# A change to a kernel

A Trainium2 kernel in Tile for eight cores. Each change is traced through the code before it is run; then its result is given, and at the end why.

## The inputs

From the reference program:

~~~python
D_MODEL = 1024
BATCH = 1
SEQ = 128
DEPTH = 1
DEC_BATCH = 1
DEC_SEQ = 128
PAST_LEN = 128
GRID_W = 64
D_MIX = D_MODEL
CONV_CH = D_MIX // 2
RWKV_DIM = D_MIX - CONV_CH
HEAD_DIM = 64
RWKV_HEADS = RWKV_DIM // HEAD_DIM
CONV_WIDTH = 31
DECAY_LORA = 64
ICLR_LORA = 64
GATE_LORA = 128
N_EXPERTS = 32
TOP_K = 4
D_FF = D_MODEL
SWIGLU_LIMIT = 7.0
SWIGLU_ALPHA = 1.702
ROUTE_BLOCK = 128
RMS_EPS = 1e-6
LN_EPS = 1e-5
GN_EPS = 64e-5
N_MOD = 6
IN_COLS = 2 * CONV_CH + 3 * RWKV_DIM
kernel_name = 'hybrid_conv_rwkv7_moe_diffusion_step'
~~~

## The kernel

This version passes the check below. Parts that the changes do not touch are left out, as marked.

~~~python
import numpy as np
import ml_dtypes
import concourse.bass as bass
import concourse.tile as tile
from concourse import mybir
F32 = mybir.dt.float32
BF = mybir.dt.bfloat16
AF = mybir.ActivationFunctionType
OP = mybir.AluOpType
ALL = ("core_a", "core_b", "hbm")
GROUPS = [list(range(8))]
CAP = 96
NPASS = (256 + CAP - 1) // CAP
DECAY = float(np.exp(-0.5))
def input_shard_spec():
    return {
        "state_wkv_fwd": (None, None, ALL, None, None),
        "state_wkv_bwd": (None, None, ALL, None, None),
        "conv_w": (None, None, ALL),
        "conv_b": (None, ALL),
        "rw_w0": (None, None, ALL),
        "rw_w2": (None, None, None, ALL),
# ... lines 23 to 30 left out
        "w_gu": (None, ALL, None, None),
        "b_gu": (None, ALL, None),
        "w_down": (None, ALL, None, None),
        "b_down": (None, ALL, None),
    }
def kernel(tc, ins, outs):
    nc = tc.nc
    V, S, G, T = nc.vector, nc.scalar, nc.gpsimd, nc.tensor
    nc.scalar.preload_act_table_set("natural_log_exp_and_others")
    p = np.arange(128)
    ident = (p[:, None] == p[None, :])
    u_s, u_i = p[:, None] < p[None, :], p[:, None] <= p[None, :]
    l_s, l_i = p[:, None] > p[None, :], p[:, None] >= p[None, :]
    id64 = (p[:, None] % 64) == np.arange(64)[None, :]
    sel0 = (p[:, None] % 16) == np.arange(32)[None, :]
    sel1 = (p[:, None] % 16 + 16) == np.arange(32)[None, :]
    hb = (p[:, None] % 32) == (np.arange(64)[None, :] % 32)
    bo64 = (p[:, None] // 64) == (p[None, :] // 64)
    fwd = (p < 64)
    cols = np.stack([np.where(fwd, 1.0, -1.0), np.where(fwd, 0.0, 1.0), np.where(fwd, -1.0, 0.0)], 1)
    iota = np.broadcast_to(np.arange(128)[None, :], (128, 128))
    parts = [("ident", ident), ("us", u_s), ("ui", u_i), ("ls", l_s), ("li", l_i), ("id64", id64),
             ("sel0", sel0), ("sel1", sel1), ("hb", hb), ("bo64", bo64), ("iota", iota), ("cols", cols)]
    off, blob = {}, []
    o = 0
    for n, a in parts:
        off[n] = (o, o + a.shape[1])
        o += a.shape[1]
        blob.append(a.astype(np.float32))
    ncst = o + (o % 2)
    blob = np.concatenate(blob + [np.zeros((128, ncst - o), np.float32)], 1).astype(ml_dtypes.bfloat16)
    cst_d = nc.inline_tensor(blob, name="cst")
    pid_sp = nc.sync.partition_id()
    pid_v = nc.vector.partition_id()
    pe = tc.sbuf_pool(name="pe", bufs=1)
    P = pe.__enter__()
    gu_t = [P.tile([128, 8, 2048], BF, name=f"gu{e}") for e in range(2)]
    dn_t = [P.tile([128, 8, 1024], BF, name=f"dn{e}") for e in range(2)]
    cst = P.tile([128, ncst], BF, name="cst")
    pay = P.tile([32, 1024], BF, name="pay")
    payg = P.tile([32, 32], BF, name="payg")
    allpay = P.tile([128, 2, 1024], BF, name="allpay")
    allg = P.tile([128, 2, 32], BF, name="allg")
    x1r = P.tile([64, 512], F32, name="x1r")
    ggr = P.tile([64, 512], F32, name="ggr")
    identf = P.tile([128, 128], F32, name="identf")
    onesf = P.tile([128, 128], F32, name="onesf")
    meanf = P.tile([128, 128], F32, name="meanf")
    hbf = P.tile([128, 64], F32, name="hbf")
    bgT = P.tile([128, 64], F32, name="bgT")
    bdn = P.tile([4, 1024], BF, name="bdn")
    epst = P.tile([128, 4], F32, name="epst")
    def C(n):
        return cst[:, off[n][0]:off[n][1]]
# ... lines 85 to 89 left out
    W = tp.__enter__()
    psp = tc.psum_pool(name="psA", bufs=8)
    PS = psp.__enter__()
    cnt = [0]
    def after(a, b, sync=True):
        tc.add_manual_dep(a.ins, b.ins.name, mybir.DependencyInfo(
            mybir.DependencyClass.Sync if sync else mybir.DependencyClass.NoSync, mybir.DependencyReason.DATA), reason="order")
    def ps(shape, dt=F32):
        cnt[0] += 1
        return PS.tile(shape, dt, name=f"ps{cnt[0]}", tag="ps", bufs=6)
    def px(shape, dt=F32):
        cnt[0] += 1
        return PS.tile(shape, dt, name=f"px{cnt[0]}", tag="px", bufs=2)
    def w(name, shape, dt=F32, **k):
        return W.tile(shape, dt, name=name, **k)
    def vec(name, tag):
        return W.tile([128, 256], F32, name=name, tag=tag)
    dma = nc.sync.dma_start
    ada_v = ins["ada_w"][0].rearrange("(k p) n -> p k n", p=128)
    win_v = ins["w_in"][0].rearrange("(k p) (j c) -> p k j c", p=128, j=5)
    wts = P.tile([128, 8, 704], BF, name="wts", tag="g2a")
    lora = wts[:, :, 0:384].rearrange("p k (i n) -> p k i n", i=3)
    wpr = wts[:, :, 384:704].rearrange("p k (i n) -> p k i n", i=5)
    early = P.tile([128, 8192], BF, name="early", tag="g2b")
    xr_t = early[:, 0:2048].rearrange("p (q n) -> p q n", q=2)
    adaA = early[:, 2048:4096].rearrange("p (k n) -> p k n", k=8)
    adaB = early[:, 4096:8192].rearrange("p (k n) -> p k n", k=8)
    crow = w("crow", [16, 128], BF)
    rowsA = w("rowsA", [56, 128], BF)
    R_KK, R_KA, R_W0, R_A0, R_RK, R_CB, R_CW, R_POST, R_FFN, R_PFF, R_LG, R_LB = 0, 1, 2, 3, 4, 5, 6, 37, 45, 53, 61, 69
    NR1, NR2 = 37, 77
    rows = w("rows", [NR2, 128], BF)
    rows2 = w("rows2", [40, 128], BF)
    w2b = w("w2b", [128, 2, 64], BF)
    g2b = w("g2b", [128, 64], BF)
    gnr = w("gnr", [128, 2, 64], BF)
# ... lines 126 to 128 left out
    bgr = w("bgr", [64, 128], BF)
    xo = w("xo", [32, 1024], BF)
    G.memset(rows2[:], 0.0)
    dma(out=crow[0:8, :], in_=ins["c_ctx"].rearrange("(k p) -> k p", p=128))
    dma(out=crow[8:16, :], in_=ins["c"][0].rearrange("(k p) -> k p", p=128))
    dma(out=cst[:], in_=cst_d[:])
    dma(out=adaA, in_=ada_v[:, :, bass.ds(pid_sp * 256, 256)])
    dma(out=rowsA[0:48, :], in_=ins["ada_b"][0].rearrange("(k p) -> k p", p=128))
    dma(out=rowsA[48:56, :], in_=ins["pre_mix_g"][0].rearrange("(k p) -> k p", p=128))
    for q, n in enumerate(("x_prompt", "x_sample")):
        dma(out=xr_t[:, q, :], in_=ins[n][0])
    for d in range(2):
        dma(out=lora[:, :, 0, d * 64:(d + 1) * 64], in_=ins["rw_w1"][0, d].rearrange("(k p) n -> p k n", p=128))
        dma(out=lora[:, :, 1, d * 64:(d + 1) * 64], in_=ins["rw_a1"][0, d].rearrange("(k p) n -> p k n", p=128))
    def wload(sl):
        dma(out=wpr[:, :, sl, :], in_=win_v[:, :, sl, bass.ds(pid_sp * 64, 64)])
    def dup(ap):
        return ap.unsqueeze(1).broadcast_to([ap.shape[0], 2, 64])
    def row2(r, n=1):
        return rows[r:r + n, :].rearrange("r (h c) -> r h c", h=2)
    dma(out=row2(R_KK), in_=dup(ins["rw_k_k"][0:1, :]))
    dma(out=row2(R_KA), in_=dup(ins["rw_k_a"][0:1, :]))
    dma(out=rows[R_W0:R_W0 + 1, :], in_=ins["rw_w0"][0].rearrange("h c -> (h c)").unsqueeze(0))
    dma(out=rows[R_A0:R_A0 + 1, :], in_=ins["rw_a0"][0].rearrange("h c -> (h c)").unsqueeze(0))
    wload(3)
    wload(2)
    dma(out=row2(R_RK), in_=dup(ins["rw_r_k"][0]))
    dma(out=row2(R_CB), in_=dup(ins["conv_b"][0:1, :]))
    dma(out=row2(R_CW, 31), in_=dup(ins["conv_w"][0]))
    dma(out=w2b[:, 0, :], in_=ins["rw_w2"][0].rearrange("h i c -> (h i) c"))
    dma(out=w2b[:, 1, :], in_=ins["rw_a2"][0].rearrange("h i c -> (h i) c"))
# ... lines 160 to 162 left out
    dma(out=lora[:, :, 2, :], in_=ins["rw_g1"][0].rearrange("(k p) n -> p k n", p=128))
    dma(out=s0r[:, 0, :], in_=ins["state_wkv_fwd"][0, 0, 0])
    dma(out=s0r[:, 1, :], in_=ins["state_wkv_bwd"][0, 0, 0])
    dma(out=g2b[:], in_=ins["rw_g2"][0])
    def load_gu(e, t, ks=range(8), k0=0, cols=1024):
        return [dma(out=t[:, k - k0, c:c + cols], in_=ins["w_gu"][0, e, k * 128:(k + 1) * 128, c:c + cols])
                for k in ks for c in range(0, 2048, cols)]
    def load_dn(e, t, cols=1024):
        return [dma(out=t[:, k, c:c + cols], in_=ins["w_down"][0, e, k * 128:(k + 1) * 128, c:c + cols])
                for k in range(8) for c in range(0, 1024, cols)]
    for k in range(0, 8, 2):
        dma(out=adaB[:, k:k + 2], in_=ada_v[:, k:k + 2, bass.ds(pid_sp * 512 + 2048, 512)])
    dma(out=gnr[:, 0, :], in_=ins["rw_gn_g"][0:1, :].partition_broadcast(128))
    dma(out=gnr[:, 1, :], in_=ins["rw_gn_b"][0:1, :].partition_broadcast(128))
    load_gu(0, gu_t[0], range(0, 2))
    dma(out=rows2[24:32, 0:64], in_=ins["conv_ln_g"][0].rearrange("(k p) -> k p", p=64))
    dma(out=rows2[32:40, 0:64], in_=ins["conv_ln_b"][0].rearrange("(k p) -> k p", p=64))
    for r, n in ((0, "post_mix_g"), (8, "pre_ffn_g"), (16, "post_ffn_g")):
        dma(out=rows2[r:r + 8, :], in_=ins[n][0].rearrange("(k p) -> k p", p=128))
    load_gu(0, gu_t[0], range(2, 8))
    dma(out=rtw[:], in_=ins["router_w"][0].rearrange("(k p) n -> p k n", p=128))
    dma(out=rtb[:], in_=ins["router_b"][0:1, :].partition_broadcast(32))
    for q, n in enumerate(("x_prompt", "x_sample")):
        dma(out=xo[q * 16:q * 16 + 16, :], in_=ins[n][0, bass.ds(pid_sp * 16, 16), :])
    V.memset(onesf[:], 1.0)
    V.memset(meanf[:], 1.0 / 1024)
    V.tensor_copy(identf[:], C("ident"))
    pc = ps([128, 16], BF)
    T.transpose(pc[:], crow[:], C("ident")[0:16, 0:16])
    cT = w("cT", [128, 16])
    V.tensor_copy(cT[:], pc[:])
    ce = w("ce", [128, 16])
    S.activation(ce[:], cT[:], AF.Exp, scale=-1.0)
    V.tensor_scalar(ce[:], ce[:], 1.0, None, OP.add)
    V.reciprocal(ce[:], ce[:])
# ... lines 198 to 201 left out
    V.tensor_tensor(cs[:, :, 2:4], cTv, cs[:, :, 0:2], OP.subtract)
    def mods(ada, nj, name):
        pm = px([128, nj, 4])
        for j in range(nj):
            for k in range(8):
                T.matmul(pm[:, j, :], ada[:, k, j * 128:(j + 1) * 128], cs[:, k, :], start=(k == 0), stop=(k == 7))
        mo = w(name, [128, nj, 2])
        t = w(name + "t", [128, nj, 2])
        S.copy(t[:], pm[:, :, 0:2])
        V.tensor_tensor(mo[:], t[:], pm[:, :, 2:4], OP.add)
        return mo
    def gather(dst, src, pattern, stream):
        with tc.collective(replica_groups=GROUPS, shared_outs=[dst], sems=1, stream=stream) as cc:
            (recv,) = cc.sems
            cc.remote_dma_broadcast_einops(dst, src, remote_sem=recv, repeat=pattern)
            cc.wait_inc(recv, 16, acquire=[dst])
    def a2a(dst, src, pattern, stream):
        with tc.collective(replica_groups=GROUPS, shared_outs=[dst], sems=1, stream=stream) as cc:
            (recv,) = cc.sems
            cc.remote_dma_broadcast_einops(dst, src, remote_sem=recv, rearrange=pattern)
            cc.wait_inc(recv, 16, acquire=[dst])
# ... lines 223 to 227 left out
    fvA = w("fvA", [128, 56])
# ... lines 229 to 244 left out
            V.tensor_scalar(dg[:, a, q, :], C("ident"), rsp[:, a, q:q + 1], None, OP.mult)
# ... lines 246 to 268 left out
    fv = w("fv", [128, NR2])
    fvc = V.tensor_copy(fv[:, 0:NR1], prow2[:])
    after(fvc, last_ht, False)
    def col(r):
        return fv[:, r:r + 1]
# ... lines 274 to 282 left out
    g2f = w("g2f", [128, 64])
# ... lines 284 to 302 left out
    cdg = w("cdg", [128, 31, 64], BF)
# ... lines 304 to 307 left out
    G.tensor_copy(hbf[:], C("hb"))
    def proj_multi(lhss):
        pp = [ps([128, 256]) for _ in lhss]
        for k in range(8):
            for a in range(2):
                for i, lhs in enumerate(lhss):
                    T.matmul(pp[i][:], lhs(k), hT[:, a, k, :], start=(k == 0 and a == 0), stop=(k == 7 and a == 1))
        return pp
# ... lines 316 to 327 left out
    T.matmul(p_a[:], w2f[:, 1, :], ta[:], start=True, stop=True)
    def sigmoid(out, in_, nbias, tmp=None):
        t = out if tmp is None else tmp
        if nbias is None:
            S.activation(t, in_, AF.Exp, scale=-1.0)
        else:
            S.activation(t, in_, AF.Exp, scale=-1.0, bias=nbias)
        S.activation(t, t, AF.Ln, bias=1.0)
        S.activation(out, t, AF.Exp, scale=-1.0)
# ... lines 337 to 348 left out
    V.tensor_scalar(kk[:], kf[:], col(R_KK), None, OP.mult)
    kk2 = vec("kk2", "vH")
    V.tensor_tensor(kk2[:], kk[:], kk[:], OP.mult)
    p_kn = ps([128, 256])
    T.matmul(p_kn[:], bo64f[:], kk2[:], start=True, stop=True)
    V.tensor_scalar(kk2[:], p_kn[:], 1e-24, None, OP.max)
    S.activation(kk2[:], kk2[:], AF.Ln)
    S.activation(kk2[:], kk2[:], AF.Exp, scale=-0.5)
    V.tensor_tensor(kk[:], kk[:], kk2[:], OP.mult)
    p_v = ps([128, 2, 64])
    for q in range(2):
        for k in range(8):
            for a in range(2):
                T.matmul(p_v[:, q, :], hT[:, a, k, q * 128:(q + 1) * 128], wpr[:, k, 4, :],
                         start=(k == 0 and a == 0), stop=(k == 7 and a == 1))
    vt = w("vt", [128, 2, 64])
    S.copy(vt[:], p_v[:])
    p_c, p_g = proj_multi([lambda k: wts[:, k, 384:384 + 128], lambda k: lora[:, k, 2, :]])
    pcs = vec("pcs", "vN")
    S.copy(pcs[:], p_c[:])
    sg = vec("sg", "vO")
    S.copy(sg[:], p_g[:])
    cl = vec("cl", "vA")
    ones1 = onesf[:]
    for q in range(2):
        qs = slice(q * 128, (q + 1) * 128)
        V.tensor_tensor_scan(cl[:, qs], ones1, lw[:, qs], 0.0, OP.mult, OP.add)
    tot = cl[:].rearrange("p (q t) -> p q t", q=2)[:, :, 127]
    nht = w("nht", [128, 2])
    V.tensor_scalar(nht[:], tot, -0.5, None, OP.mult)
    eh = w("eh", [128, 2])
    S.activation(eh[:], nht[:], AF.Exp, scale=-1.0)
    Y = vec("Y", "vI")
    for q in range(2):
        qs = slice(q * 128, (q + 1) * 128)
        V.tensor_scalar(Y[:, qs], cl[:, qs], nht[:, q:q + 1], sgn[:, 0:1], OP.add, OP.mult)
    gm = vec("gm", "vH")
    em = vec("em", "vB")
    V.scalar_tensor_tensor(gm[:], lw[:], sgn[:, 1:2], Y[:], OP.mult, OP.add)
    V.scalar_tensor_tensor(em[:], lw[:], sgn[:, 2:3], Y[:], OP.mult, OP.add)
# ... lines 389 to 398 left out
    def q3(t):
        return t[:].rearrange("p (q t) -> p q t", q=2)
    V.scalar_tensor_tensor(ar[:, :, 0, :], q3(kk), -1.0, q3(eE), OP.mult, OP.mult)
    bt = vec("bt", "vL")
    V.tensor_tensor(bt[:], kk[:], av[:], OP.mult)
    V.tensor_tensor(bt[:], bt[:], eN[:], OP.mult)
    kt = vec("kt", "vM")
# ... lines 406 to 410 left out
    for q in range(2):
        T.matmul(p_bc[:, q:q + 1], rkd[:, q * 128:(q + 1) * 128], rkc[:], start=True, stop=True)
    bc = w("bc", [128, 2])
    V.tensor_copy(bc[:], p_bc[:])
    ps0 = ps([128, 64], BF)
    T.transpose(ps0[:], s0r[:].rearrange("i d j -> i (d j)"), C("ident")[0:64, 0:64])
    s0s = w("s0s", [128, 64])
    V.tensor_scalar(s0s[:], ps0[:], eh[:, 1:2], None, OP.mult)
    s0b = w("s0b", [128, 2, 64])
    G.memset(s0b[:], 0.0)
    for h in range(2):
        hs = slice(h * 64, h * 64 + 64)
        G.tensor_copy(s0b[hs, h, :], s0s[hs, :])
    wo = P.tile([128, 8, 1024], BF, name="wo", tag="g2a")
    for i in range(2):
        v = ins["w_out"][0, i * 512:(i + 1) * 512, :].rearrange("(r p) n -> p r n", p=64)
        for r in range(0, 8, 2):
            dma(out=wo[i * 64:(i + 1) * 64, r:r + 2], in_=v[:, r:r + 2])
    dma(out=bgr[:], in_=ins["b_gu"][0].rearrange("e (m p) -> (e m) p", p=128))
    dma(out=bdn[:], in_=ins["b_down"][0])
    load_dn(0, dn_t[0])
    load_gu(1, gu_t[1], cols=512)
    def bR(ap, n=8):
        return ap.unsqueeze(1).broadcast_to([ap.shape[0], n, ap.shape[1]])
    MT = w("MTt", [128, 2, 2, 2, 2, 128], tag="MT")
    slv = w("slvt", [128, 2048], tag="slv")
    TX = slv[:, 0:1024].rearrange("p (q a d x n) -> p q a d x n", q=2, a=2, d=2, x=2)
    PP = slv[:, 1024:1536].rearrange("p (q a d n) -> p q a d n", q=2, a=2, d=2)
    PD = slv[:, 1536:1792].rearrange("p (q d n) -> p q d n", q=2, d=2)
    Z = slv[:, 1792:2048].rearrange("p (q d n) -> p q d n", q=2, d=2)
    hb_ = [slice(0, 64), slice(64, 128)]
    for d in range(2):
        hs = hb_[d]
        pb = ps([128, 2, 2, 128])
        pA = ps([128, 2, 64])
        for q in range(2):
            T.matmul(pb[:, q].rearrange("p a t -> p (a t)"), bt[hs, q * 128:(q + 1) * 128], ar[hs, q].rearrange("p a t -> p (a t)"), start=True, stop=True)
        for q in range(2):
            for h in range(2):
# ... lines 450 to 498 left out
    U = w("U", [128, 2, 2, 64])
    def half(d, src, first):
        h = d if first else 1 - d
        r = hb_[h]
        pu = ps([128, 2, 64])
        for q in range(2):
            T.matmul(pu[r, q], TX[r, q, 0, d, 1, :], src[r, q, d, :], start=True, stop=True)
        if d:
            S.copy(U[r, :, d, :], pu[r])
        else:
            V.tensor_copy(U[r, :, d, :], pu[r])
    for d in range(2):
# ... lines 511 to 513 left out
        pu = ps([128, 2, 64])
        for q in range(2):
            T.matmul(pu[r1, q], MT[r0, d, 0, q, 0, r1], U[r0, q, d, :], start=True, stop=True)
        V.tensor_tensor(Z[r1, :, d, :], Z[r1, :, d, :], pu[r1], OP.add)
    for d in range(2):
        half(d, Z, False)
    sgt = vec("sgt", "vP")
    S.activation(sgt[0:64, :], pcs[64:128, :], AF.Exp, scale=-1.0)
    S.activation(sgt[0:64, :], sgt[0:64, :], AF.Ln, bias=1.0)
    S.activation(sgt[0:64, :], sgt[0:64, :], AF.Exp, scale=-1.0)
    uf = W.tile([64, 256], F32, name="uf", tag="vA")
    G.tensor_tensor(uf[:], pcs[0:64, :], sgt[0:64, :], OP.mult)
    up = w("up", [128, 4, 94], BF)
    G.memset(up[:], 0.0)
    tl = w("tl", [64, 256], BF)
    th = w("th", [64, 256], BF)
    S.copy(th[:], uf[:])
    V.tensor_tensor(tl[:], uf[:], th[:], OP.subtract)
    for src, r in ((th, slice(0, 64)), (tl, slice(64, 128))):
        G.tensor_copy(up[r, 0, 15:94], src[:, 0:79])
        G.tensor_copy(up[r, 1, 0:79], src[:, 49:128])
        G.tensor_copy(up[r, 2:4, 15:79], src[:, 128:256].rearrange("p (s t) -> p s t", s=2))
    p_cv = px([128, 4, 64])
    for tp_ in range(31):
        cs_ = slice((tp_ % 2) * 64, (tp_ % 2) * 64 + 64)
        T.matmul(p_cv[cs_], cdg[:, tp_, :], up[:, :, tp_:tp_ + 64], start=(tp_ < 2), stop=(tp_ >= 29))
    cvs = W.tile([64, 8, 2, 16], F32, name="cvs", tag="vB")
    cvo = W.tile([64, 256], F32, name="cvo", tag="vC")
    S.activation(cvo[:], p_cv[64:128].rearrange("p a b -> p (a b)"), AF.Identity, bias=fv[0:64, R_CB:R_CB + 1])
    def qst(ap):
        return ap.rearrange("p (q s t) -> p s q t", q=2, s=8)
    V.tensor_tensor(cvs[:], qst(p_cv[0:64].rearrange("p a b -> p (a b)")), qst(cvo[:]), OP.add)
    prow3 = px([128, 40], BF)
    T.transpose(prow3[:], rows2[:], C("ident")[0:40, 0:40])
    V.tensor_copy(fv[:, NR1:NR2], prow3[:])
    cve = w("cve", [64, 8, 32])
    a2a(cve[:], cvs[:].rearrange("p s q t -> p (s q t)"), "R p (S t) -> S p R t", "c")
    sigmoid(sg[:], sg[:], None)
    p_gt = px([128, 2, 64])
    for q in range(2):
        T.matmul(p_gt[:, q, :], sg[:, q * 128:(q + 1) * 128], g2f[:], start=True, stop=True)
    gg = w("gg", [128, 2, 64])
    gb = w("gb", [128, 2, 64])
    V.tensor_tensor(gg[:], p_gt[:], gnr[:, 0, :].unsqueeze(1).broadcast_to([128, 2, 64]), OP.mult)
    for q in range(2):
        V.scalar_tensor_tensor(gb[:, q, :], vt[:, q, :], bc[:, q:q + 1], gnr[:, 1, :], OP.mult, OP.add)
    V.tensor_tensor(gb[:], gb[:], p_gt[:], OP.mult)
    mB = mods(adaB, 4, "mB")
    mgr = w("mgr", [128, 8, 8])
    gather(mgr[:], mB[:].rearrange("p j s -> p (j s)"), "R p f -> S p R f", "b")
    mg = w("mg", [128, 4, 8, 2])
    V.tensor_tensor(mg[:].rearrange("p j c s -> p (j c) s"), mgr[:].rearrange("p r (m s) -> p (r m) s", m=4),
                    fvA[:, 16:48].unsqueeze(2).broadcast_to([128, 32, 2]), OP.add)
    def fcol(r):
        return fv[:, r:r + 8].unsqueeze(2).broadcast_to([128, 8, 2])
    gg1 = w("gg1", [128, 8, 2])
    V.tensor_tensor(gg1[:], mg[:, 0], fcol(R_POST), OP.mult)
    gs2 = w("gs2", [128, 8, 2])
    V.scalar_tensor_tensor(gs2[:], mg[:, 2], 1.0, fcol(R_FFN), OP.add, OP.mult)
    gg2 = w("gg2", [128, 8, 2])
    V.tensor_tensor(gg2[:], mg[:, 3], fcol(R_PFF), OP.mult)
    po_pre = w("po_pre", [128, 2, 64])
    p_pre = px([128, 2, 64])
    for q in range(2):
        T.matmul(p_pre[:, q], MT[:, 0, 1, q, 1, :], vt[:, q, :], start=True, stop=False)
        T.matmul(p_pre[:, q], MT[:, 1, 1, q, 1, :], vt[:, q, :], start=False, stop=(q == 0))
        if q == 1:
            T.matmul(p_pre[:, q], ar[:, 1, 1, :], s0s[:], start=False, stop=True)
    S.copy(po_pre[:], p_pre[:])
    p_xo = px([128, 8, 32], BF)
    for c in range(8):
        T.transpose(p_xo[:, c, :], xo[:, c * 128:(c + 1) * 128], C("ident")[0:32, 0:32])
    xoT = W.tile([128, 8, 2, 16], F32, name="xoT", tag="vG")
    V.tensor_copy(xoT[:].rearrange("p c q t -> p c (q t)"), p_xo[:])
    p_bg = px([128, 64], BF)
    T.transpose(p_bg[:], bgr[:], C("ident")[0:64, 0:64])
    V.tensor_copy(bgT[:], p_bg[:])
    p_u = ps([128, 2, 64])
    for q in range(2):
        for d in range(2):
            T.matmul(p_u[:, q], MT[:, d, 0, q, 1, :], U[:, q, d, :], start=(d == 0), stop=(d == 1))
    po = w("po", [128, 2, 64])
    V.tensor_tensor(po[:], p_u[:], po_pre[:], OP.add)
# ... lines 597 to 601 left out
    grs = w("grs", [128, 2])
    S.activation(grs[:], mv[:, :, 1], AF.Ln, bias=epst[:, 2:3])
    S.activation(grs[:], grs[:], AF.Exp, scale=-0.5)
    on = w("on", [128, 2, 64])
    for q in range(2):
# ... lines 607 to 613 left out
    csq = W.tile([64, 8, 32], F32, name="csq", tag="vD")
# ... lines 615 to 639 left out
        src = p_ot[q * 64:(q + 1) * 64, :].rearrange("p (r t) -> p r t", r=8)
        S.copy(mix_in[64:128, 0, :, q * 16:(q + 1) * 16], src)
        V.tensor_tensor(mix_in[64:128, 1, :, q * 16:(q + 1) * 16], src, mix_in[64:128, 0, :, q * 16:(q + 1) * 16], OP.subtract)
    gu2b = P.tile([128, 4, 2048], BF, name="gu2b", tag="g2b")
    load_gu(2, gu2b, range(4, 8), 4, cols=512)
    p_mx = ps([128, 8, 32])
    for m in range(8):
        for r in range(8):
            for a in range(2):
                T.matmul(p_mx[:, m, :], wo[:, r, m * 128:(m + 1) * 128], mix_in[:, a, r, :],
                         start=(r == 0 and a == 0), stop=(r == 7 and a == 1))
    def rms_bcast(src, name):
        sq = w(name + "sq", [128, 8, 32], tag="vA")
        S.activation(sq[:], src, AF.Square)
        s1 = w(name + "s1", [128, 32])
        V.tensor_reduce(s1[:], sq[:].rearrange("p c t -> p t c"), mybir.AxisListType.X, OP.add)
        pq = ps([128, 32])
        T.matmul(pq[:], meanf[:], s1[:], start=True, stop=True)
        rs = w(name + "rs", [128, 32])
        S.activation(rs[:], pq[:], AF.Ln, bias=epst[:, 0:1])
        S.activation(rs[:], rs[:], AF.Exp, scale=-0.5)
        return rs
    def b16(ap):
        return ap.unsqueeze(3).broadcast_to([128, 8, 2, 16])
    def cqt(ap):
        return ap.rearrange("p c (q t) -> p c q t", q=2)
    x1 = W.tile([128, 8, 2, 16], F32, name="x1", tag="vH")
    x1f = x1[:].rearrange("p c q t -> p c (q t)")
# ... lines 668 to 677 left out
    h2p = w("h2p", [128, 8, 32], BF)
    S.copy(h2p[:], h2f)
    p_lg = ps([32, 32])
    for c in range(8):
        T.matmul(p_lg[:], h2f[:, c, :], rtf[:, c, :], start=(c == 0), stop=(c == 7))
    p_ht = ps([32, 8, 128], BF)
    for c in range(8):
        T.transpose(p_ht[:, c, :], h2p[:, c, :], C("ident"))
    S.copy(pay[:, 0:512], p_ht[:, 0:4].rearrange("p c d -> p (c d)"))
    V.tensor_copy(pay[:, 512:1024], p_ht[:, 4:8].rearrange("p c d -> p (c d)"))
    lg = w("lg", [32, 32])
    V.tensor_tensor(lg[:], p_lg[:], rtb[:], OP.add)
    m8 = w("m8", [32, 8])
    V.max(m8[:], lg[:])
    nm = w("nm", [32, 1])
    V.tensor_scalar(nm[:], m8[:, 0:1], -1.0, None, OP.mult)
    ex = w("ex", [32, 32])
    S.activation(ex[:], lg[:], AF.Exp, bias=nm[:])
    gs = w("gs", [32, 1])
    V.scalar_tensor_tensor(ex[:], lg[:], m8[:, 3:4], ex[:], OP.is_ge, OP.mult, accum_out=gs[:])
    V.reciprocal(gs[:], gs[:])
    V.tensor_scalar(payg[:], ex[:], gs[:], None, OP.mult)
    with tc.collective(replica_groups=GROUPS, shared_outs=[allpay[:], allg[:]], sems=2, stream="p") as cc:
        r1, r2 = cc.sems
        for q in range(2):
            cc.remote_dma_broadcast_einops(allpay[:, q, :], pay[q * 16:q * 16 + 16, :], remote_sem=r1, repeat="R t f -> S (R t) f")
        for q in range(2):
            cc.remote_dma_broadcast_einops(allg[:, q, :], payg[q * 16:q * 16 + 16, :], remote_sem=r2, repeat="R t f -> S (R t) f")
        cc.wait_inc(r2, 32, acquire=[allg[:]])
        cc.wait_inc(r1, 32, acquire=[allpay[:]])
    x4 = w("x4", [128, 2, 4, 2, 32], tag="cdg")
    for h in range(2):
        V.tensor_copy(x4[:, 0, :, h, :], x1f[:, h * 4:h * 4 + 4, :])
        G.tensor_copy(x4[:, 1, :, h, :].rearrange("p c (q t) -> p c q t", q=2), gg2[:, h * 4:h * 4 + 4, :].unsqueeze(3).broadcast_to([128, 4, 2, 16]))
    for i, dst in ((0, x1r), (1, ggr)):
        p_x = ps([64, 4, 128])
        for c in range(4):
            T.transpose(p_x[:, c, :], x4[:, i, c].rearrange("p h t -> p (h t)"), identf[:])
        S.copy(dst[:], p_x[:].rearrange("p c d -> p (c d)"))
    fs = w("fs", [128, 2, 128], tag="vE")
    V.tensor_scalar(fs[:, 0, :], bt[:, 0:128], eh[:, 0:1], None, OP.mult)
    V.tensor_scalar(fs[:, 1, :], kt[:, 0:128], eh[:, 0:1], None, OP.mult)
    p_fs = ps([128, 2, 128])
    for i in range(2):
        T.transpose(p_fs[:, i, :], fs[:, i, :], identf[:])
    fst = w("fst", [128, 2, 128], tag="vF")
    S.copy(fst[:], p_fs[:])
    p_sf = ps([64, 2, 64])
    for d in range(2):
        T.matmul(p_sf[:, d, :], U[:, 0, d, :], fst[:, 0, d * 64:(d + 1) * 64], start=True, stop=False)
        T.matmul(p_sf[:, d, :], vt[:, 0, :], fst[:, 1, d * 64:(d + 1) * 64], start=False, stop=True)
    sfo = w("sfo", [64, 128], BF)
    S.copy(sfo[:], p_sf[:].rearrange("p d j -> p (d j)"))
    sfg = P.tile([64, 8, 128], BF, name="sfg")
    gather(sfg[:], sfo[:], "R p f -> S p R f", "s")
    psp.__exit__(None, None, None)
    tp.__exit__(None, None, None)
    xp = tc.sbuf_pool(name="exp", bufs=1, reuse_waits="tile")
    X = xp.__enter__()
    dn_t.append(X.tile([128, 8, 1024], BF, name="dn2"))
    py_p = tc.psum_pool(name="psY", bufs=1)
    PY = py_p.__enter__()
    pw_p = tc.psum_pool(name="psW", bufs=4)
    PW = pw_p.__enter__()
    def pw(shape, dt=F32):
        cnt[0] += 1
        return PW.tile(shape, dt, name=f"pw{cnt[0]}", tag="pw")
    y = [[PY.tile([128, 512], F32, name=f"y{q}{h}") for h in range(2)] for q in range(2)]
    gown = X.tile([128, 2, 4], F32, name="gown")
    gall = allg
    gcp = V.tensor_copy(gown[:], gall[:, :, bass.ds(pid_v * 4, 4)])
    gu2a = P.tile([128, 4, 2048], BF, name="gu2a", tag="g2a")
# ... lines 750 to 752 left out
    sel = X.tile([128, 2, 4], BF, name="sel")
    V.tensor_scalar(sel[:], gown[:], 0.0, None, OP.is_gt)
    selc = X.tile([128, 2, 4], F32, name="selc")
    V.tensor_copy(selc[:], sel[:])
    onesb = X.tile([128, 128], BF, name="onesb")
# ... lines 758 to 764 left out
    rk = X.tile([128, 3, 4], F32, name="rk")
    V.tensor_copy(rk[:], p_rk2[:])
    def select(j, Pt, e, val):
        for q in range(2):
            r = rk[:, q, e]
            if j:
                rt = X.tile([128, 1], F32, name=f"rt{j}", tag="rt", bufs=2)
                V.tensor_scalar(rt[:], r, float(j * CAP), None, OP.subtract)
                r = rt[:]
            V.tensor_scalar(Pt[:, q, :], C("iota")[:, 0:CAP], r, val[:, q, e], OP.is_equal, OP.mult)
    def gather_tokens(Pt, xge):
        for hh in range(2):
            pg = pw([128, 4, CAP])
            for c in range(4):
                cc_ = (hh * 4 + c) * 128
                for q in range(2):
                    T.matmul(pg[:, c, :], allpay[:, q, cc_:cc_ + 128], Pt[:, q, :], start=(q == 0), stop=(q == 1))
            if hh:
                V.tensor_copy(xge[:, 4:8, :], pg[:])
            else:
                S.copy(xge[:, 0:4, :], pg[:])
    def scatter_mat(Pt, pgte):
        p_pt = pw([CAP, 2, 128], BF)
        for q in range(2):
            T.transpose(p_pt[:, q, :], Pt[:, q, :], C("ident"))
        S.copy(pgte, p_pt[:])
    sig = []
    def expert(gu, dn, xge, Pt, pgte, bias, last, nm, nxt=None):
        act = X.tile([128, 8, CAP], BF, name=f"act{nm}", tag="act", bufs=2)
        for hf in range(2):
            pgl = [pw([128, 4, CAP]) for _ in range(2)]
            for gl in range(2):
                for mi in range(4):
                    m = gl * 8 + hf * 4 + mi
                    for k in range(8):
                        T.matmul(pgl[gl][:, mi, :], gu(k, m), xge[:, k, :], start=(k == 0), stop=(k == 7))
            g = X.tile([128, 4, CAP], BF, name=f"g{nm}{hf}", tag="g", bufs=2)
            l = X.tile([128, 4, CAP], BF, name=f"l{nm}{hf}", tag="l", bufs=2)
            sgm = X.tile([128, 4, CAP], BF, name=f"sgm{nm}{hf}", tag="sgm", bufs=2)
            V.tensor_tensor(g[:], pgl[0][:], bias(0, hf), OP.add)
            V.tensor_scalar(g[:], g[:], 7.0, None, OP.min)
            sig.append(S.activation(sgm[:], g[:], AF.Sigmoid, scale=1.702))
            V.tensor_tensor(l[:], pgl[1][:], bias(1, hf), OP.add)
            V.tensor_scalar(l[:], l[:], 7.0, -7.0, OP.min, OP.max)
            V.scalar_tensor_tensor(l[:], l[:], 1.0, g[:], OP.add, OP.mult)
            V.tensor_tensor(act[:, hf * 4:hf * 4 + 4, :], l[:], sgm[:], OP.mult)
        if nxt is not None:
            gather_tokens(Pm[:, nxt], xg[:, nxt])
        scatter_mat(Pt, pgte)
        oe = X.tile([CAP, 1024], BF, name=f"oe{nm}", tag="oe", bufs=2)
        for h in range(2):
            pd = pw([CAP, 512])
            for k in range(8):
                T.matmul(pd[:], act[:, k, :], dn[:, k, h * 512:(h + 1) * 512], start=(k == 0), stop=(k == 7))
            if h:
                V.tensor_copy(oe[:, 512:1024], pd[:])
            else:
                S.copy(oe[:, 0:512], pd[:])
        for h in range(2):
            for q in range(2):
                T.matmul(y[q][h][:], pgte[:, q, :], oe[:, h * 512:(h + 1) * 512], start=False, stop=last)
    def slab(t):
        return lambda k, m: t[:, k, m * 128:(m + 1) * 128]
    gu_f = [slab(gu_t[0]), slab(gu_t[1]),
            lambda k, m: (gu2a if k < 4 else gu2b)[:, k % 4, m * 128:(m + 1) * 128], slab(gu_t[0])]
    dn_t.append(dn_t[0])
    Pm = X.tile([128, 4, 2, CAP], BF, name="Pm")
    Pg = X.tile([128, 4, 2, CAP], BF, name="Pg")
    xg = X.tile([128, 4, 8, CAP], BF, name="xg", tag="xg")
    pgt = X.tile([CAP, 4, 2, 128], BF, name="pgt")
    def one(t):
        return t.rearrange("p q (e o) -> p q e o", o=1)
    for e in range(4):
        select(0, Pm[:, e], slice(e, e + 1), selc)
    for e in range(4):
        select(0, Pg[:, e], slice(e, e + 1), gown)
    def bias_of(bt_, e0):
        def f(gl, hf):
            c0 = e0 + gl * 8 + hf * 4
            return bt_[:, c0:c0 + 4].unsqueeze(2).broadcast_to([128, 4, CAP])
        return f
    gather_tokens(Pm[:, 0], xg[:, 0])
    gob = X.tile([128, 2, 4], BF, name="gob")
    V.tensor_copy(gob[:], gown[:])
    p_go = pw([4, 2, 128], BF)
    for q in range(2):
        T.transpose(p_go[:, q, :], gob[:, q, :], C("ident"))
    goT = X.tile([4, 2, 128], BF, name="goT")
    S.copy(goT[:], p_go[:])
    for q in range(2):
        for h in range(2):
            T.matmul(y[q][h][:], goT[:, q, :], bdn[:, h * 512:(h + 1) * 512], start=True, stop=False)
    for e in range(4):
        if e == 3:
            load_gu(3, gu_t[0])
            load_dn(3, dn_t[0])
        expert(gu_f[e], dn_t[e], xg[:, e], Pg[:, e], pgt[:, e], bias_of(bgT, e * 16), e == 3, f"{e}", e + 1 if e < 3 else None)
    after(S.preload_act_table_set("natural_log_exp_and_others"), sig[-1], False)
    sel32 = X.tile([128, 2, 32], BF, name="sel32")
    V.tensor_scalar(sel32[:], allg[:], 0.0, None, OP.is_gt)
    p_cn = pw([128, 32])
    for q in range(2):
        T.matmul(p_cn[:], onesb[:], sel32[:, q, :], start=(q == 0), stop=(q == 1))
    ovs = X.tile([128, 1], F32, name="ovs")
    V.tensor_reduce(ovs[:], p_cn[:], mybir.AxisListType.X, OP.max)
    V.tensor_scalar(ovs[:], ovs[:], float(CAP), 0.0, OP.subtract, OP.max)
    ovi = X.tile([128, 1], mybir.dt.int32, name="ovi")
    V.tensor_copy(ovi[:], ovs[:])
    def combine(nm):
        yb = X.tile([128, 2, 1024], BF, name="yb" + nm, tag="yb")
        yr = X.tile([128, 2, 1024], BF, name="yr" + nm, tag="yr")
        for h in range(2):
            V.tensor_copy(yb[:, h, 0:512], y[0][h][:])
            S.copy(yb[:, h, 512:1024], y[1][h][:])
            a2a(yr[:, h, :], yb[:, h, :], "R (S t) f -> S (R t) f", f"y{h}" + nm)
        p_y = pw([64, 512])
        for h in range(2):
            for q in range(2):
                T.matmul(p_y[h * 32:h * 32 + 32, :], C(f"sel{q}"), yr[:, h, q * 512:(q + 1) * 512], start=(q == 0), stop=(q == 1))
        ysq = X.tile([64, 512], BF, name="ysq" + nm, tag="ysq")
        sy = X.tile([64, 1], F32, name="sy" + nm, tag="sy")
        S.activation(ysq[:], p_y[:], AF.Square, accum_out=sy[:])
        fo = X.tile([64, 512], F32, name="fo" + nm, tag="fo")
        V.tensor_tensor(fo[:], p_y[:], ggr[:], OP.mult)
        p_sy = pw([64, 1])
        T.matmul(p_sy[:], hbf[0:64, :], sy[:], start=True, stop=True)
        S.activation(sy[:], p_sy[:], AF.Ln, scale=1.0 / 1024, bias=epst[0:64, 0:1])
        S.activation(sy[:], sy[:], AF.Exp, scale=-0.5)
        fob = X.tile([64, 512], BF, name="fob" + nm, tag="fob")
        V.scalar_tensor_tensor(fob[:], fo[:], sy[:], x1r[:], OP.mult, OP.add)
        fg = X.tile([64, 8, 512], BF, name="fg" + nm, tag="xg")
        gather(fg[:], fob[:], "R p f -> S p R f", "f" + nm)
        for h in range(2):
            for q in range(2):
                eng = nc.sync if q else nc.scalar
                g0 = h * 32 + q * 16
                eng.dma_start(out=outs[q][0].rearrange("(r t) d -> t r d", t=16)[:, :, h * 512:(h + 1) * 512], in_=fg[g0:g0 + 16, :, :])
    combine("")
    for d in range(2):
        dma(out=outs[2 + d][0, 0].rearrange("h i j -> i h j"), in_=sfg[:, :, d * 64:(d + 1) * 64])
    nov = nc.values_load(ovi[0:1, 0:1], min_val=0, max_val=1024)
    with tc.If(nov > 0):
        xg2 = X.tile([128, 8, CAP], BF, name="xg2")
        pgt2 = X.tile([CAP, 2, 128], BF, name="pgt2")
        Pm2 = X.tile([128, 2, CAP], BF, name="Pm2")
        bg2 = X.tile([128, 16], F32, name="bg2")
        with tc.For_i(0, 4) as ei:
            gsl = ins["w_gu"][0, bass.ds(ei, 1)].rearrange("e (k p) n -> p (e k) n", p=128)
            dsl = ins["w_down"][0, bass.ds(ei, 1)].rearrange("e (k p) n -> p (e k) n", p=128)
            for k in range(8):
                dma(out=gu_t[0][:, k, :], in_=gsl[:, k, :])
                dma(out=dn_t[0][:, k, :], in_=dsl[:, k, :])
            V.tensor_copy(bg2[:], bgT[:, bass.ds(ei * 16, 16)])
            for j in range(1, NPASS):
# ... lines 919 to 926 left out
~~~

## The check

Each version is built for the chip and then run in the instruction-level simulator with its race detector on. The run must end, and the outputs must be finite and agree with the reference within bounds. A version can fail by a data race, a semaphore race, a deadlock, NaN or inf, wrong values, a read of memory that it has not written, or a refusal by the build. The simulator fills memory that was never written with NaN and refuses most reads of bytes that still belong to an earlier tile. Tile gives a tile its slot at its first write; tiles of one tag take their slots in the order in which the code first writes them, while other ready work may be reordered; a deadlock over slots is found when the kernel is built.

## Change 1, to the kernel above

~~~diff
--- before.py
+++ after.py
@@ -44,7 +44,7 @@
     id64 = (p[:, None] % 64) == np.arange(64)[None, :]
     sel0 = (p[:, None] % 16) == np.arange(32)[None, :]
     sel1 = (p[:, None] % 16 + 16) == np.arange(32)[None, :]
-    hb = (p[:, None] % 32) == (np.arange(64)[None, :] % 32)
+    hb = ((p[:, None] // 32) == (np.arange(64)[None, :] // 32)) & ((p[:, None] % 16) == (np.arange(64)[None, :] % 16))
     bo64 = (p[:, None] // 64) == (p[None, :] // 64)
     fwd = (p < 64)
     cols = np.stack([np.where(fwd, 1.0, -1.0), np.where(fwd, 0.0, 1.0), np.where(fwd, -1.0, 0.0)], 1)
@@ -181,6 +181,8 @@
         dma(out=rows2[r:r + 8, :], in_=ins[n][0].rearrange("(k p) -> k p", p=128))
     load_gu(0, gu_t[0], range(2, 8))
     dma(out=rtw[:], in_=ins["router_w"][0].rearrange("(k p) n -> p k n", p=128))
+    dma(out=bgr[:], in_=ins["b_gu"][0].rearrange("e (m p) -> (e m) p", p=128))
+    dma(out=bdn[:], in_=ins["b_down"][0])
     dma(out=rtb[:], in_=ins["router_b"][0:1, :].partition_broadcast(32))
     for q, n in enumerate(("x_prompt", "x_sample")):
         dma(out=xo[q * 16:q * 16 + 16, :], in_=ins[n][0, bass.ds(pid_sp * 16, 16), :])
@@ -363,11 +365,33 @@
                          start=(k == 0 and a == 0), stop=(k == 7 and a == 1))
     vt = w("vt", [128, 2, 64])
     S.copy(vt[:], p_v[:])
-    p_c, p_g = proj_multi([lambda k: wts[:, k, 384:384 + 128], lambda k: lora[:, k, 2, :]])
-    pcs = vec("pcs", "vN")
-    S.copy(pcs[:], p_c[:])
-    sg = vec("sg", "vO")
-    S.copy(sg[:], p_g[:])
+    (p_c,) = proj_multi([lambda k: wts[:, k, 384:384 + 128]])
+    (p_g,) = proj_multi([lambda k: lora[:, k, 2, :]])
+    mB = mods(adaB, 4, "mB")
+    mgr = w("mgr", [128, 8, 8])
+    gather(mgr[:], mB[:].rearrange("p j s -> p (j s)"), "R p f -> S p R f", "b")
+    p_xo = px([128, 8, 32], BF)
+    for c in range(8):
+        T.transpose(p_xo[:, c, :], xo[:, c * 128:(c + 1) * 128], C("ident")[0:32, 0:32])
+    xoT = W.tile([128, 8, 2, 16], F32, name="xoT", tag="vG")
+    V.tensor_copy(xoT[:].rearrange("p c q t -> p c (q t)"), p_xo[:])
+    p_bg = px([128, 64], BF)
+    T.transpose(p_bg[:], bgr[:], C("ident")[0:64, 0:64])
+    V.tensor_copy(bgT[:], p_bg[:])
+    prow3 = px([128, 40], BF)
+    T.transpose(prow3[:], rows2[:], C("ident")[0:40, 0:40])
+    V.tensor_copy(fv[:, NR1:NR2], prow3[:])
+    mg = w("mg", [128, 4, 8, 2])
+    V.tensor_tensor(mg[:].rearrange("p j c s -> p (j c) s"), mgr[:].rearrange("p r (m s) -> p (r m) s", m=4),
+                    fvA[:, 16:48].unsqueeze(2).broadcast_to([128, 32, 2]), OP.add)
+    def fcol(r):
+        return fv[:, r:r + 8].unsqueeze(2).broadcast_to([128, 8, 2])
+    gg1 = w("gg1", [128, 8, 2])
+    V.tensor_tensor(gg1[:], mg[:, 0], fcol(R_POST), OP.mult)
+    gs2 = w("gs2", [128, 8, 2])
+    V.scalar_tensor_tensor(gs2[:], mg[:, 2], 1.0, fcol(R_FFN), OP.add, OP.mult)
+    gg2 = w("gg2", [128, 8, 2])
+    V.tensor_tensor(gg2[:], mg[:, 3], fcol(R_PFF), OP.mult)
     cl = vec("cl", "vA")
     ones1 = onesf[:]
     for q in range(2):
@@ -426,8 +450,6 @@
         v = ins["w_out"][0, i * 512:(i + 1) * 512, :].rearrange("(r p) n -> p r n", p=64)
         for r in range(0, 8, 2):
             dma(out=wo[i * 64:(i + 1) * 64, r:r + 2], in_=v[:, r:r + 2])
-    dma(out=bgr[:], in_=ins["b_gu"][0].rearrange("e (m p) -> (e m) p", p=128))
-    dma(out=bdn[:], in_=ins["b_down"][0])
     load_dn(0, dn_t[0])
     load_gu(1, gu_t[1], cols=512)
     def bR(ap, n=8):
@@ -517,22 +539,31 @@
         V.tensor_tensor(Z[r1, :, d, :], Z[r1, :, d, :], pu[r1], OP.add)
     for d in range(2):
         half(d, Z, False)
-    sgt = vec("sgt", "vP")
-    S.activation(sgt[0:64, :], pcs[64:128, :], AF.Exp, scale=-1.0)
-    S.activation(sgt[0:64, :], sgt[0:64, :], AF.Ln, bias=1.0)
-    S.activation(sgt[0:64, :], sgt[0:64, :], AF.Exp, scale=-1.0)
-    uf = W.tile([64, 256], F32, name="uf", tag="vA")
-    G.tensor_tensor(uf[:], pcs[0:64, :], sgt[0:64, :], OP.mult)
+    pcs = W.tile([64, 256], F32, name="pcs", tag="vN")
+    S.copy(pcs[:], p_c[0:64, :])
+    sgt = W.tile([64, 256], F32, name="sgt", tag="vP")
+    sigmoid(sgt[:], p_c[64:128, :], None, sgt[:])
+    uf = W.tile([64, 256], F32, name="uf", tag="vO")
+    G.tensor_tensor(uf[:], pcs[:], sgt[:], OP.mult)
     up = w("up", [128, 4, 94], BF)
     G.memset(up[:], 0.0)
-    tl = w("tl", [64, 256], BF)
-    th = w("th", [64, 256], BF)
-    S.copy(th[:], uf[:])
-    V.tensor_tensor(tl[:], uf[:], th[:], OP.subtract)
-    for src, r in ((th, slice(0, 64)), (tl, slice(64, 128))):
-        G.tensor_copy(up[r, 0, 15:94], src[:, 0:79])
-        G.tensor_copy(up[r, 1, 0:79], src[:, 49:128])
-        G.tensor_copy(up[r, 2:4, 15:79], src[:, 128:256].rearrange("p (s t) -> p s t", s=2))
+    def parts(r):
+        return ((up[r, 0, 15:94], uf[:, 0:79]), (up[r, 1, 0:79], uf[:, 49:128]),
+                (up[r, 2:4, 15:79], uf[:, 128:256].rearrange("p (s t) -> p s t", s=2)))
+    for (hi, u), (lo, _) in zip(parts(slice(0, 64)), parts(slice(64, 128))):
+        S.copy(hi, u)
+        G.tensor_tensor(lo, u, hi, OP.subtract)
+    sg = vec("sg", "vQ")
+    sigmoid(sg[:], p_g[:], None)
+    p_gt = px([128, 2, 64])
+    for q in range(2):
+        T.matmul(p_gt[:, q, :], sg[:, q * 128:(q + 1) * 128], g2f[:], start=True, stop=True)
+    gg = w("gg", [128, 2, 64])
+    gb = w("gb", [128, 2, 64])
+    V.tensor_tensor(gg[:], p_gt[:], gnr[:, 0, :].unsqueeze(1).broadcast_to([128, 2, 64]), OP.mult)
+    for q in range(2):
+        V.scalar_tensor_tensor(gb[:, q, :], vt[:, q, :], bc[:, q:q + 1], gnr[:, 1, :], OP.mult, OP.add)
+    V.tensor_tensor(gb[:], gb[:], p_gt[:], OP.mult)
     p_cv = px([128, 4, 64])
     for tp_ in range(31):
         cs_ = slice((tp_ % 2) * 64, (tp_ % 2) * 64 + 64)
@@ -543,35 +574,8 @@
     def qst(ap):
         return ap.rearrange("p (q s t) -> p s q t", q=2, s=8)
     V.tensor_tensor(cvs[:], qst(p_cv[0:64].rearrange("p a b -> p (a b)")), qst(cvo[:]), OP.add)
-    prow3 = px([128, 40], BF)
-    T.transpose(prow3[:], rows2[:], C("ident")[0:40, 0:40])
-    V.tensor_copy(fv[:, NR1:NR2], prow3[:])
     cve = w("cve", [64, 8, 32])
     a2a(cve[:], cvs[:].rearrange("p s q t -> p (s q t)"), "R p (S t) -> S p R t", "c")
-    sigmoid(sg[:], sg[:], None)
-    p_gt = px([128, 2, 64])
-    for q in range(2):
-        T.matmul(p_gt[:, q, :], sg[:, q * 128:(q + 1) * 128], g2f[:], start=True, stop=True)
-    gg = w("gg", [128, 2, 64])
-    gb = w("gb", [128, 2, 64])
-    V.tensor_tensor(gg[:], p_gt[:], gnr[:, 0, :].unsqueeze(1).broadcast_to([128, 2, 64]), OP.mult)
-    for q in range(2):
-        V.scalar_tensor_tensor(gb[:, q, :], vt[:, q, :], bc[:, q:q + 1], gnr[:, 1, :], OP.mult, OP.add)
-    V.tensor_tensor(gb[:], gb[:], p_gt[:], OP.mult)
-    mB = mods(adaB, 4, "mB")
-    mgr = w("mgr", [128, 8, 8])
-    gather(mgr[:], mB[:].rearrange("p j s -> p (j s)"), "R p f -> S p R f", "b")
-    mg = w("mg", [128, 4, 8, 2])
-    V.tensor_tensor(mg[:].rearrange("p j c s -> p (j c) s"), mgr[:].rearrange("p r (m s) -> p (r m) s", m=4),
-                    fvA[:, 16:48].unsqueeze(2).broadcast_to([128, 32, 2]), OP.add)
-    def fcol(r):
-        return fv[:, r:r + 8].unsqueeze(2).broadcast_to([128, 8, 2])
-    gg1 = w("gg1", [128, 8, 2])
-    V.tensor_tensor(gg1[:], mg[:, 0], fcol(R_POST), OP.mult)
-    gs2 = w("gs2", [128, 8, 2])
-    V.scalar_tensor_tensor(gs2[:], mg[:, 2], 1.0, fcol(R_FFN), OP.add, OP.mult)
-    gg2 = w("gg2", [128, 8, 2])
-    V.tensor_tensor(gg2[:], mg[:, 3], fcol(R_PFF), OP.mult)
     po_pre = w("po_pre", [128, 2, 64])
     p_pre = px([128, 2, 64])
     for q in range(2):
@@ -580,14 +584,6 @@
         if q == 1:
             T.matmul(p_pre[:, q], ar[:, 1, 1, :], s0s[:], start=False, stop=True)
     S.copy(po_pre[:], p_pre[:])
-    p_xo = px([128, 8, 32], BF)
-    for c in range(8):
-        T.transpose(p_xo[:, c, :], xo[:, c * 128:(c + 1) * 128], C("ident")[0:32, 0:32])
-    xoT = W.tile([128, 8, 2, 16], F32, name="xoT", tag="vG")
-    V.tensor_copy(xoT[:].rearrange("p c q t -> p c (q t)"), p_xo[:])
-    p_bg = px([128, 64], BF)
-    T.transpose(p_bg[:], bgr[:], C("ident")[0:64, 0:64])
-    V.tensor_copy(bgT[:], p_bg[:])
     p_u = ps([128, 2, 64])
     for q in range(2):
         for d in range(2):
@@ -692,7 +688,8 @@
     nm = w("nm", [32, 1])
     V.tensor_scalar(nm[:], m8[:, 0:1], -1.0, None, OP.mult)
     ex = w("ex", [32, 32])
-    S.activation(ex[:], lg[:], AF.Exp, bias=nm[:])
+    last_exp = S.activation(ex[:], lg[:], AF.Exp, bias=nm[:])
+    after(S.preload_act_table_set("sigmoid_and_others"), last_exp, False)
     gs = w("gs", [32, 1])
     V.scalar_tensor_tensor(ex[:], lg[:], m8[:, 3:4], ex[:], OP.is_ge, OP.mult, accum_out=gs[:])
     V.reciprocal(gs[:], gs[:])
@@ -705,18 +702,18 @@
             cc.remote_dma_broadcast_einops(allg[:, q, :], payg[q * 16:q * 16 + 16, :], remote_sem=r2, repeat="R t f -> S (R t) f")
         cc.wait_inc(r2, 32, acquire=[allg[:]])
         cc.wait_inc(r1, 32, acquire=[allpay[:]])
-    x4 = w("x4", [128, 2, 4, 2, 32], tag="cdg")
+    x4 = w("x4", [128, 2, 4, 2, 2, 16], tag="cdg")
     for h in range(2):
-        V.tensor_copy(x4[:, 0, :, h, :], x1f[:, h * 4:h * 4 + 4, :])
-        G.tensor_copy(x4[:, 1, :, h, :].rearrange("p c (q t) -> p c q t", q=2), gg2[:, h * 4:h * 4 + 4, :].unsqueeze(3).broadcast_to([128, 4, 2, 16]))
+        V.tensor_copy(x4[:, 0, :, :, h, :], x1[:, h * 4:h * 4 + 4])
+        G.tensor_copy(x4[:, 1, :, :, h, :], gg2[:, h * 4:h * 4 + 4, :].unsqueeze(3).broadcast_to([128, 4, 2, 16]))
     for i, dst in ((0, x1r), (1, ggr)):
         p_x = ps([64, 4, 128])
         for c in range(4):
-            T.transpose(p_x[:, c, :], x4[:, i, c].rearrange("p h t -> p (h t)"), identf[:])
+            T.transpose(p_x[:, c, :], x4[:, i, c].rearrange("p q h t -> p (q h t)"), identf[:])
         S.copy(dst[:], p_x[:].rearrange("p c d -> p (c d)"))
     fs = w("fs", [128, 2, 128], tag="vE")
-    V.tensor_scalar(fs[:, 0, :], bt[:, 0:128], eh[:, 0:1], None, OP.mult)
-    V.tensor_scalar(fs[:, 1, :], kt[:, 0:128], eh[:, 0:1], None, OP.mult)
+    G.tensor_scalar(fs[:, 0, :], bt[:, 0:128], eh[:, 0:1], None, OP.mult)
+    G.tensor_scalar(fs[:, 1, :], kt[:, 0:128], eh[:, 0:1], None, OP.mult)
     p_fs = ps([128, 2, 128])
     for i in range(2):
         T.transpose(p_fs[:, i, :], fs[:, i, :], identf[:])
@@ -789,7 +786,7 @@
             T.transpose(p_pt[:, q, :], Pt[:, q, :], C("ident"))
         S.copy(pgte, p_pt[:])
     sig = []
-    def expert(gu, dn, xge, Pt, pgte, bias, last, nm, nxt=None):
+    def expert(gu, dn, xge, Pt, pgte, bias, last, nm, mid=None):
         act = X.tile([128, 8, CAP], BF, name=f"act{nm}", tag="act", bufs=2)
         for hf in range(2):
             pgl = [pw([128, 4, CAP]) for _ in range(2)]
@@ -808,8 +805,8 @@
             V.tensor_scalar(l[:], l[:], 7.0, -7.0, OP.min, OP.max)
             V.scalar_tensor_tensor(l[:], l[:], 1.0, g[:], OP.add, OP.mult)
             V.tensor_tensor(act[:, hf * 4:hf * 4 + 4, :], l[:], sgm[:], OP.mult)
-        if nxt is not None:
-            gather_tokens(Pm[:, nxt], xg[:, nxt])
+        if mid is not None:
+            mid()
         scatter_mat(Pt, pgte)
         oe = X.tile([CAP, 1024], BF, name=f"oe{nm}", tag="oe", bufs=2)
         for h in range(2):
@@ -834,31 +831,34 @@
     pgt = X.tile([CAP, 4, 2, 128], BF, name="pgt")
     def one(t):
         return t.rearrange("p q (e o) -> p q e o", o=1)
-    for e in range(4):
-        select(0, Pm[:, e], slice(e, e + 1), selc)
-    for e in range(4):
-        select(0, Pg[:, e], slice(e, e + 1), gown)
     def bias_of(bt_, e0):
         def f(gl, hf):
             c0 = e0 + gl * 8 + hf * 4
             return bt_[:, c0:c0 + 4].unsqueeze(2).broadcast_to([128, 4, CAP])
         return f
+    select(0, Pm[:, 0], slice(0, 1), selc)
     gather_tokens(Pm[:, 0], xg[:, 0])
-    gob = X.tile([128, 2, 4], BF, name="gob")
-    V.tensor_copy(gob[:], gown[:])
-    p_go = pw([4, 2, 128], BF)
-    for q in range(2):
-        T.transpose(p_go[:, q, :], gob[:, q, :], C("ident"))
-    goT = X.tile([4, 2, 128], BF, name="goT")
-    S.copy(goT[:], p_go[:])
-    for q in range(2):
-        for h in range(2):
-            T.matmul(y[q][h][:], goT[:, q, :], bdn[:, h * 512:(h + 1) * 512], start=True, stop=False)
+    def between(e):
+        if e < 3:
+            select(0, Pm[:, e + 1], slice(e + 1, e + 2), selc)
+            gather_tokens(Pm[:, e + 1], xg[:, e + 1])
+        select(0, Pg[:, e], slice(e, e + 1), gown)
+        if e == 0:
+            gob = X.tile([128, 2, 4], BF, name="gob")
+            V.tensor_copy(gob[:], gown[:])
+            p_go = pw([4, 2, 128], BF)
+            for q in range(2):
+                T.transpose(p_go[:, q, :], gob[:, q, :], C("ident"))
+            goT = X.tile([4, 2, 128], BF, name="goT")
+            S.copy(goT[:], p_go[:])
+            for q in range(2):
+                for h in range(2):
+                    T.matmul(y[q][h][:], goT[:, q, :], bdn[:, h * 512:(h + 1) * 512], start=True, stop=False)
     for e in range(4):
         if e == 3:
             load_gu(3, gu_t[0])
             load_dn(3, dn_t[0])
-        expert(gu_f[e], dn_t[e], xg[:, e], Pg[:, e], pgt[:, e], bias_of(bgT, e * 16), e == 3, f"{e}", e + 1 if e < 3 else None)
+        expert(gu_f[e], dn_t[e], xg[:, e], Pg[:, e], pgt[:, e], bias_of(bgT, e * 16), e == 3, f"{e}", lambda: between(e))
     after(S.preload_act_table_set("natural_log_exp_and_others"), sig[-1], False)
     sel32 = X.tile([128, 2, 32], BF, name="sel32")
     V.tensor_scalar(sel32[:], allg[:], 0.0, None, OP.is_gt)
@@ -880,7 +880,7 @@
         p_y = pw([64, 512])
         for h in range(2):
             for q in range(2):
-                T.matmul(p_y[h * 32:h * 32 + 32, :], C(f"sel{q}"), yr[:, h, q * 512:(q + 1) * 512], start=(q == 0), stop=(q == 1))
+                T.matmul(p_y[q * 32:q * 32 + 32, :], C(f"sel{h}"), yr[:, h, q * 512:(q + 1) * 512], start=(h == 0), stop=(h == 1))
         ysq = X.tile([64, 512], BF, name="ysq" + nm, tag="ysq")
         sy = X.tile([64, 1], F32, name="sy" + nm, tag="sy")
         S.activation(ysq[:], p_y[:], AF.Square, accum_out=sy[:])
@@ -894,10 +894,10 @@
         V.scalar_tensor_tensor(fob[:], fo[:], sy[:], x1r[:], OP.mult, OP.add)
         fg = X.tile([64, 8, 512], BF, name="fg" + nm, tag="xg")
         gather(fg[:], fob[:], "R p f -> S p R f", "f" + nm)
-        for h in range(2):
-            for q in range(2):
-                eng = nc.sync if q else nc.scalar
-                g0 = h * 32 + q * 16
+        for q in range(2):
+            eng = nc.sync if q else nc.scalar
+            for h in range(2):
+                g0 = q * 32 + h * 16
                 eng.dma_start(out=outs[q][0].rearrange("(r t) d -> t r d", t=16)[:, :, h * 512:(h + 1) * 512], in_=fg[g0:g0 + 16, :, :])
     combine("")
     for d in range(2):
~~~

### Trace

1. The diff, hunk by hunk.
 - `hb`: new 128×64 mask.
 - `bgr`, `bdn` loads move ahead of the `rtb` load, and their old lines go.
 - `p_c` and `p_g` become two `proj_multi` calls (tag "ps", 6 slots) and their early copies go. `mB`, `mgr`, `p_xo`, `xoT` (tag "vG"), `p_bg`, `prow3`, `mg`, `gg1`, `gs2`, `gg2` move up to before `cl`.
 - Gate block: `pcs`, `sgt` become 64-row tiles read from `p_c`; `uf` takes tag "vO"; `th`, `tl` go; `sg` takes tag "vQ"; `p_gt`, `gg`, `gb` move before `p_cv`. Three old blocks are removed.
 - `last_exp` plus a sigmoid table preload.
 - `x4` becomes [128,2,4,2,2,16]; `fs` moves to GpSimd.
 - `expert` takes `mid`; `between(e)` holds select, gather and the bias start.
 - `p_y` uses rows `q*32`; the output loop uses `q*32 + h*16`.

2. Row order at the end. Does every user agree on row = q*32 + h*16 + t?
 - `x4[:, 0, :, :, h, :]` is [128,4,2,16] and `x1[:, h*4:h*4+4]` is [128,4,2,16]. Strides are c 64, q 32, h 16, t 1, so `"p q h t -> p (q h t)"` is contiguous, and the transpose gives rows q*32+h*16+t. The `gg2` copy has the same shape.
 - `sel0` sends partition p to column p%16 and `sel1` to p%16+16. `p_y[q*32:...]` with `sel{h}` on `yr[:, h, q*512:...]` lands token t at q*32+h*16+t. `yb[:, h, 0:512]` comes from `y[0][h]`, so the first index is h and the half is q, as read.
 - `hb`: row p meets column n when p//32 and p%16 match, that is same q and t, both h. Row 5 sums with row 21, row 37 with row 53. Only `hbf[0:64]` is used here.
 - Output: q=1, h=0 reads rows 32..47 into `outs[1]`, columns 0..511. All agree.

3. `p_y` accumulation. The order is (h0,q0,start), (h0,q1,start), (h1,q0), (h1,q1). Two groups are open in one bank. Does the second start clear the first group's bits? q0 writes partitions 0..31 and q1 writes 32..63, one quadrant each. The Trainium skill's PSUM page says a `first_mm` clears the bank times the quadrants written, and that groups in different quadrants of one bank are independent. Both h1 matmuls therefore add.

4. `between`. `lambda: between(e)` binds late, but `expert` calls `mid()` inside the same trip, so e is 0, 1, 2, 3.
 - Trip 0: before the loop, `Pm[:,0]` is selected and `xg[:,0]` gathered. `mid` selects `Pm[:,1]`, gathers `xg[:,1]`, writes `Pg[:,0]`, and issues the four `start=True` matmuls on `y`. `scatter_mat(Pt, ...)` then reads `Pg[:,0]`, and the `start=False` matmuls on `y` come last.
 - Trip 2 prepares expert 3. Trip 3 writes only `Pg[:,3]`, then `last` closes.
 - `pw` has 4 slots: two `pg`, `p_go`, `p_pt`, each with an evacuation that needs no later tile. `bdn` and `gown` are written earlier. The left-out second-pass calls to `expert` cannot be checked; every parameter up to `nm` keeps its position.

5. The gate block.
 - `pcs` reads `p_c[0:64]`; `sigmoid(sgt[:], p_c[64:128, :], None, sgt[:])` is ScalarE reading PSUM partitions 64..127 into SBUF partitions 0..63, legal for the engine. `sgt[:]` is fully written by the first Exp before Ln reads it.
 - `uf` on GpSimd has only SBUF operands, so the ban on PSUM there is respected.
 - `parts` yields three pairs. `S.copy(hi, u)` writes bf16 on partitions 0..63; `G.tensor_tensor(lo, u, hi, OP.subtract)` reads both inputs from partitions 0..63 and writes 64..127. The residue u − bf16(u) equals the former `tl`. Shapes: 79 and 79, 79 and 79, [2,64] and [2,64]. `G.memset(up[:])` precedes and overlaps, so tracked dependencies order it.
 - GpSimd reads partitions that another of its cores may have written (`uf`, `up`)? `uf` partitions are produced and read on the same 16-partition core, and `hi` comes from ScalarE. The memset and `lo` write the same partitions 64..127 through different input cores, which Tile's own semaphores cover as a tracked overlap.
 - The name `parts` was a list, last read when the blob was built. Nothing printed reads it later.

6. Space. "vQ" adds 1024 B per partition; `th` and `tl` remove 512 + 512 B. Net zero if "vQ" is new.

7. "ps" slots. `p_c` and `p_g` now live from the projection to after `half(d, Z, False)`. Six slots less two leaves four. Printed takers in between: `p_bc`, `ps0`, then `pb` and `pA` per d (four for both d), then one `pu` at a time, each with its own copy or add. Does any evacuation need a fifth tile? The printed ones do not: `pu` is read by the next operation. Lines 450 to 498 are left out, so a group of five simultaneous tiles there cannot be excluded. Releasing `p_c` needs only ScalarE copies that depend on `p_c`, and its readers do not depend on the solve.

8. "px" slots (2). Order: `pm`, `p_xo`, `p_bg`, `prow3`, `p_gt`, `p_cv`, `p_pre`. `pm` drains through `t` and `mo`. `p_xo` drains into `xoT`, which needs "vG". `p_bg` and `prow3` drain into `bgT` and `fv` and can share the other slot. No printed tile needs three.

9. "vG". `xoT` is now first written before `cl`, and its readers sit late, with `x1`. Would a "vG" tile written between wait on it for ever? Printed tags between are vA, vI, vH, vB, vL, vM; lines 389 to 398 and 406 to 410 are left out, as are the declarations of `kk` and its peers. If the holder is an earlier tile such as `kk`, its last printed reads (`ar`, `bt`) need nothing from `xoT`, and other ready work may pass the waiting copy. A cycle needs an unseen "vG" tile after the new place; no printed line shows one.

10. Moved reads.
 - `bgr` is loaded before its transpose; `xo`, `rows2` and `adaB` loads all precede.
 - `fv[:, NR1:NR2]` is written by `prow3` before `fcol` reads rows 37, 45 and 53.
 - `mgr` is gathered before `mg`. The gather depends only on `adaB` and `cs`, so no core waits on a later step of another.
 - `gb` reads `bc`, `vt` and `gnr`, all written before the gate block.

11. The sigmoid preload follows `last_exp`, which depends through `lg` on every earlier printed Exp and Ln: gates, group norm and RMS. Afterwards only copies run until Sigmoid, and the final preload still returns to Ln and Exp. Copy is a filler in every set by the Trainium skill's ScalarE page.

12. `G.tensor_scalar` on `fs` takes `bt`, `kt` and the [128,1] column `eh[:, 0:1]`, all SBUF float32. No PSUM operand. The Trainium skill names no ban on this operation for the engine.

13. Weighing. No fault follows from the printed lines. The residual risks are a slot cycle from steps 7 and 9 in unseen lines, then a builder refusal in step 12. The riskiest new access is the interleaved `p_y` accumulation, closed by `p_y[q*32:q*32 + 32, :]` giving each group its own quadrant. A pass is forecast, with a slot deadlock as the main alternative.

Verdict before the run: it passes the check (chance of passing: 77 in 100).

### Result

The version passed the check.

## Why change 1 passed

A near version produced NaN or inf:

~~~text
concourse.bass_interp.WorkerFailure: Worker process crashed during simulation: 6 (exit code 1)
Worker 6 raised bass_rust.NonfiniteError: px20_582 has 8192 nan elements, 100%
~~~

From that version to this one (the hunks that bear on the fault; one other is left out):

~~~diff
--- before.py
+++ after.py
@@ -449,6 +451,4 @@
         for r in range(0, 8, 2):
             dma(out=wo[i * 64:(i + 1) * 64, r:r + 2], in_=v[:, r:r + 2])
-    dma(out=bgr[:], in_=ins["b_gu"][0].rearrange("e (m p) -> (e m) p", p=128))
-    dma(out=bdn[:], in_=ins["b_down"][0])
     load_dn(0, dn_t[0])
     load_gu(1, gu_t[1], cols=512)
~~~

The easiest place to break was the moved `p_bg` block. Change 1 puts `T.transpose(p_bg[:], bgr[:], C("ident")[0:64, 0:64])` before `cl`. The old `dma(out=bgr[:], ...)` stood far below that, after the `wo` loads. Tile derives dependencies from the order in which the code writes and reads a tile, so a load traced after the transpose cannot feed it; it becomes a later write that waits for the read.

The line that keeps it right is the `bgr` load now placed before the `rtb` load, ahead of every reader. The `bdn` load moves with it, but its first printed read is in `between(0)`, after either place.

The printed hunk removes these loads from their old place; the left-out hunk stands above it and adds two lines net (449 becomes 451), which fits the two loads placed before the `rtb` load. Its message is `px20_582 has 8192 nan elements, 100%`. 8192 is 128 × 64, the shape of `p_bg = px([128, 64], BF)`, a `px` tile; of the neighbouring `px` tiles, `p_xo` has 32768 elements and `prow3` 5120. No other printed `px` tile has 8192 elements, and `p_bg` is the only one filled from `bgr`, so `p_bg` is the tile named. All of `bgr` was still unwritten, which the simulator fills with NaN, so the whole transpose is NaN. The deciding rule comes from the code's order and the stated check. On a chip the transpose would read stale SBUF bytes as biases (not run).

The trace in hindsight. The forecast was right. Step 10 decided it: "`bgr` is loaded before its transpose", the line the near version lacks. The final step names `p_y` as the riskiest access instead; the near failure shows the moved read was the nearer danger, though `p_y` is sound.

Step 8 holds: the printed `px` tiles stand in the order it gives, and `pm`, `p_bg` and `prow3` each drain at once, while the copy that drains `p_xo` first needs the "vG" slot for `xoT`. Step 9's list of printed tags is incomplete: between the new place of `xoT` and `x1` the code also writes tiles of "MT", "slv", "vN", "vP", "vO", "vQ", "vC" and "vD"; none is "vG", so its conclusion stands. Step 7 says that only copies release `p_c`; one reader is a copy, the other is the first Exp in `sigmoid(sgt[:], p_c[64:128, :], None, sgt[:])`, which changes nothing for the slots.

Steps 7 and 9 rested on left-out lines; the pass settles that no slot cycle exists there. Step 6 rested on "vQ" being new. The pass also settles that the build accepts GpSimd `tensor_scalar` in step 12.

To carry over. When a change moves a read of a loaded tile earlier in a Tile kernel, check that the load of that tile is also traced before the new place, because a load left below it becomes a later overwrite and the read finds unwritten bytes.
